# A change to a kernel

A Trainium2 kernel in raw Bass. Each change is traced through the code before it is run; then its result is given, and at the end why.

## The inputs

From the reference program:

~~~python
D_MODEL = 1024
BATCH = 1
SEQ = 256
DEPTH = 2
A_HEADS = 4
A_DK = 64
A_DV = 64
B_HEADS = 8
B_GROUPS = 2
B_HPG = B_HEADS // B_GROUPS
B_DH = 64
C_HEADS = 4
C_DH = 64
MIX_WIDTH = A_HEADS * A_DV + B_HEADS * B_DH + C_HEADS * C_DH
D_FF = 4 * D_MODEL
ROPE_THETA = 500000.0
ROT_DIM = B_DH // 4
EPS = 1e-6
NEG_BIG = -1e30
POS_BIG = 1e30
TINY = 1e-30
HGRN_CHUNK = 64
CMP_BLOCK = 32
CMP_STRIDE = 16
CMP_HIDDEN = 128
SEL_BLOCK = 64
SEL_TOPK = 16
WINDOW = 512
NSA_QBLOCK = 64
FOX_QBLOCK = 128
IN_SPLIT = (
    A_HEADS * A_DK, A_HEADS * A_DK, A_HEADS * A_DV, A_HEADS * A_DV,
    B_HEADS * B_DH,
    B_GROUPS * B_DH, B_GROUPS * B_DH,
    B_GROUPS * B_DH, B_GROUPS * B_DH,
    B_GROUPS * B_DH, B_GROUPS * B_DH,
    3 * B_HEADS,
    C_HEADS * C_DH, C_HEADS * C_DH, C_HEADS * C_DH, C_HEADS,
)
IN_WIDTH = sum(IN_SPLIT)
CTX_LEN = 256
GRID_W = 64
HALF = 0.5
D_FF_2 = 2816
N_ADA = 9
CONV_CH = 384
CONV_K = 31
N_HEADS = 8
Q_LORA = 384
KV_LORA = 256
QK_NOPE = 64
def setup_inputs(seed=0):
    out = dict(first_inputs(seed))
    for name, value in second_inputs(seed + 1).items():
        if name != "x":
            out[name + "_2"] = value
    return out
def setup_inputs(seed=0):
    import zlib
    import numpy as np
    out = dict(_drawn_inputs(seed))
    spreads = {}
    factors = {'norm1_g': 2.701,
     'hgrn_lb_logits': 4.128,
     'hgrn_onorm_g': 7.458,
     'nsa_qn_g': 8.0,
     'nsa_kn_g': 8.0,
     'nsa_cmp_pos': 8.0,
     'fox_qn_g': 8.0,
     'fox_kn_g': 8.0,
     'fox_fb': 54.104,
     'ctx_2': 8.0,
     'c_ctx_2': 3.484,
     'b_ada_2': 5.036,
     'g_ffn1_2': 8.0,
     'g_mix_2': 8.0,
     'b_dw_2': 63.257,
     'ln_g_conv_2': 64.0,
     'ln_b_conv_2': 64.0,
     'b_pw_conv_2': 50.68,
     'g_qnorm_2': 8.0,
     'w_uq_2': 4.855,
     'g_kvnorm_2': 8.0,
     'b_fourier_2': 57.067,
     'b_bgate_2': 41.358,
     'g_ffn2_2': 8.0,
     'g_final_2': 7.745}
    for name, (base, spread) in spreads.items():
        noise = np.random.default_rng([zlib.crc32(name.encode()), seed]).standard_normal(out[name].shape)
        drawn = base * np.exp(spread * noise) if base else spread * noise
        out[name] = jnp.asarray(drawn.astype(out[name].dtype))
    for name, factor in factors.items():
        out[name] = (out[name] * factor).astype(out[name].dtype)
    return out
~~~

## The kernel

This version passes the check below. Parts that the changes do not touch are left out, as marked.

~~~python
from contextlib import ExitStack
import numpy as np
import concourse.bass as bass
from concourse import mybir
F32 = mybir.dt.float32
U32 = mybir.dt.uint32
F32R = mybir.dt.float32r
ALU = mybir.AluOpType
ACT = mybir.ActivationFunctionType
AX_X = mybir.AxisListType.X
P = 128
D = 1024
KT = D // P
T = 256
TT = T // P
DEPTH = 2
# ... lines 17 to 26 left out
FF2 = 22
# ... lines 28 to 37 left out
class Product:
    def __init__(self, chunk, group, n, tiles, split, split0):
        self.chunk, self.group, self.n, self.tiles, self.cpg = chunk, group, n, tiles, len(tiles)
        self.split, self.split0 = split, split0
class Segment:
    def __init__(self, pattern, chunk, times, at):
        self.pattern, self.chunk, self.times, self.at = pattern, chunk, times, at
class Group:
    def __init__(self, m, at, i, per):
        self.m, self.at, self.i, self.per = m, at, i, per
class Unit:
    def __init__(self, kind, tt, h=0, g=0, hh=0, tile0=0, first=True, last=True):
        self.kind, self.tt, self.h, self.g, self.hh, self.tile0 = kind, tt, h, g, hh, tile0
        self.first, self.last, self.lo = first, last, hh * DH
SLOTS = 4
SLOT_TILES = 8
def stream_plan():
    plan, chunk, group, split0 = {}, 0, 0, 0
    order = []
    for l in range(DEPTH):
        order += [("in_t", l, 18, (8,), ()), ("in_a", l, 7, (8,), ()), ("cmp", l, 2, (8,) * 4, ()),
# ... lines 59 to 70 stand in the diff
        split0 += n * len(split)
        if name not in ("ada", "uv"):
            group += n
    return plan
PLAN = stream_plan()
def period(chunks):
    return next(n for n in range(2, 2 * SLOTS + 1, 2) if n * chunks % SLOTS == 0)
def segments():
    out, seen, pos = [], {}, 0
    for lin in PLAN.values():
        pattern = lin.tiles if len(set(lin.tiles)) > 1 else lin.tiles[:1]
        times = lin.n * lin.cpg // len(pattern)
        if out and out[-1].pattern == pattern:
            out[-1].times += times
        else:
            out.append(Segment(pattern, pos, times, dict(seen)))
        for w in pattern:
            seen[w] = seen.get(w, 0) + times
        pos += times * len(pattern)
# ... lines 90 to 98 left out
    at, out = 0, {}
# ... lines 100 to 111 left out
def shape_constants():
# ... lines 113 to 171 left out
    row, col = np.repeat(np.arange(T // 64), 64), np.tile(np.arange(64), T // 64)
    ang = np.concatenate([row[None] * inv[:, None]] * 2 + [col[None] * inv[:, None]] * 2, 0).astype(np.float32)
# ... lines 174 to 179 left out
        for name, (at, n) in at_of.items():
# ... lines 181 to 214 left out
        for name, (at, n) in at_of.items():
# ... lines 216 to 218 left out
def tiles(w):
# ... lines 220 to 228 left out
def pack_stream(a):
# ... lines 230 to 237 left out
    for l in range(DEPTH):
        w = a["w_in"][l]
        for lo, hi in ((256, 512), (0, 256), (1792, 1920), (2048, 2176), (1024, 1536), (2328, 2840),
                       (1536, 1792), (768, 1024)):
            halves(tiles(w[:, lo:hi]), 8)
        halves(tiles(np.concatenate([w[:, 2304:2328], w[:, 3096:3100]], 1)), 8)
        for lo, hi in ((512, 768), (1920, 2048), (2176, 2304), (2840, 3096)):
            halves(tiles(w[:, lo:hi]), 8)
        for which in range(2):
            t = a["nsa_cmp_w1"][l, which].reshape(CMP_L, DH, P).transpose(1, 0, 2)
# ... lines 248 to 250 left out
        halves(tiles(a["w_ada_2"][l]), 8)
        halves(tiles(a["w_o"][l]), 8)
        halves(tiles(a["w_up"][l]), 8)
        halves(tiles(a["w_down"][l]), 8)
# ... lines 255 to 258 left out
    for l in range(DEPTH):
        pairs(tiles(a["w1_ffn1_2"][l]), tiles(a["w3_ffn1_2"][l]))
        halves(tiles(a["w2_ffn1_2"][l]), 8)
        w = a["w_in_2"][l]
        pairs(tiles(w[:, 0:384]), tiles(w[:, 384:768]))
        halves(tiles(w[:, 1152:1408]), 8)
        halves(tiles(place(w[:, 1408:1440], NOPE)), 8)
        halves(tiles(w[:, 768:1152]), 8)
        halves(tiles(w[:, 1440:1952]), 8)
        uq = a["w_uq_2"][l].reshape(384, QH, QK)
        ukv = a["w_ukv_2"][l].reshape(256, QH, NOPE + 64)
        for h in range(QH):
            halves(tiles(place(uq[:, h], 0)), 3)
        for h in range(QH):
            halves(tiles(place(ukv[:, h, :NOPE], 0)), 2)
        v = ukv[:, :, NOPE:].reshape(2, P, 4, P).transpose(1, 0, 2, 3)
        put(v.reshape(P, 8, P))
        gate = tiles(a["w_bgate_2"][l])
        pw, four, om = (tiles(a[n][l]) for n in ("w_pw_conv_2", "w_fourier_2", "w_o_mla_2"))
# ... lines 278 to 280 left out
        halves(tiles(a["w_out_2"][l]), 8)
        pairs(tiles(a["w1_ffn2_2"][l]), tiles(a["w3_ffn2_2"][l]))
        halves(tiles(a["w2_ffn2_2"][l]), 8)
# ... lines 284 to 286 left out
class Semaphores:
    def __init__(self, sem):
# ... lines 289 to 295 left out
        self.normed = sem("normed")
# ... lines 297 to 350 left out
        self.c_ms = sem("c_ms")
        self.c_rs = sem("c_rs")
        self.c_n = sem("c_n")
        self.q_rot = sem("q_rot")
        self.q_done = sem("q_done")
        self.kr_rot = sem("kr_rot")
        self.kr_done = sem("kr_done")
        self.v_done = sem("v_done")
        self.f_mm = sem("f_mm")
        self.f_sb = sem("f_sb")
        self.sig_g = sem("sig_g")
        self.silu = sem("silu")
        self.padded = sem("padded")
        self.final = sem("final")
        self.ada_row = sem("ada_row")
        self.ada_t = sem("ada_t")
        self.ada_out = sem("ada_out")
        self.w_hi = sem("w_hi")
        self.w_lo = sem("w_lo")
# ... lines 370 to 375 stand in the diff
        def sb(name, shape, dt=F32):
            at = free[0]
            free[0] += -(-4 * int(np.prod(shape[1:])) // 32) * 32
            assert free[0] <= nc.sbuf_usable_end, name
            return nc.alloc_sbuf_tensor_at(name, shape, dt, offset=at)
        def sem(name):
            return stack.enter_context(nc.semaphore(name))
        ring = sb("ring", [P, SLOTS, SLOT_TILES * P])
        w_hi = sb("w_hi", [P, 2, SLOT_TILES * P], F32R)
        w_lo = sb("w_lo", [P, 2, SLOT_TILES * P], F32R)
        res = sb("res", [P, KT, 2 * T])
        hn_hi = sb("hn_hi", [P, KT, 2 * T], F32R)
        hn_lo = sb("hn_lo", [P, KT, 2 * T], F32R)
        hid = sb("hid", [P, FF2 * 2 * T])
        work = sb("work", [P, 14336])
        con0 = sb("con0", [P, CONST_SETS[0][1]])
        con12 = sb("con12", [P, max(CONST_SETS[1][1], CONST_SETS[2][1])])
        par0 = sb("par0", [P, PARAM_SETS[0][1]])
        par12 = sb("par12", [P, max(PARAM_SETS[1][1], PARAM_SETS[2][1])])
# ... lines 395 to 398 left out
        hid2 = hid[:, :].rearrange("p (m t) -> p m t", t=2 * T)
        sq = work[:, 4096:8192].rearrange("p (m t) -> p m t", t=2 * T)
        bank = [stack.enter_context(nc.psum_tensor(f"bank{b}", [P, 512], F32)) for b in range(8)]
# ... lines 402 to 415 left out
        limit = sum(x.n * x.cpg for x in PLAN.values()) if 2 in blocks else PLAN["ffn1", 0].chunk
# ... lines 417 to 473 left out
        def turns(eng, lin, tail=0):
            per = period(lin.cpg)
            first = per if lin.chunk < SLOTS else 0
            end = (lin.n - tail) // per
            if end - first // per < 2:
                for m in range(lin.n):
                    yield Group(m, m, 0, per)
                return
            for m in range(first):
                yield Group(m, m, 0, per)
            with eng.Fori(first // per, end) as i:
                for j in range(per):
                    yield Group(i * per + j, j, i, per)
            for m in range(end * per, lin.n):
                yield Group(m, m, 0, per)
# ... lines 489 to 494 left out
        def split_number(lin, g, j):
            return lin.split0 + g.at * len(lin.split) + j + g.i * (g.per * len(lin.split))
        def split_high(act, lin, g, j):
            n_split = len(lin.split)
            at = Group(g.m, g.at + j // n_split, g.i, g.per)
            c = lin.split[j % n_split]
            slot, number = slot_of(lin, at, c), split_number(lin, g, j)
            even = (lin.split0 + g.at * n_split + j) % 2
            wait_weights(act, lin, at, c)
            if not (isinstance(number, int) and number < 2):
                act.wait_ge(s.lo_used, number)
            w = lin.tiles[c] * P
            act.activation(w_hi[:, even, 0:w], ring[:, slot, 0:w], ACT.Copy).then_inc(s.w_hi, 1)
        def split_low(eng, lin, g, j):
            n_split = len(lin.split)
            at = Group(g.m, g.at + j // n_split, g.i, g.per)
            c = lin.split[j % n_split]
            slot = slot_of(lin, at, c)
            even = (lin.split0 + g.at * n_split + j) % 2
            number = split_number(lin, g, j)
            eng.wait_ge(s.w_hi, number + 1)
            w = lin.tiles[c] * P
            eng.tensor_tensor(w_lo[:, even, 0:w], ring[:, slot, 0:w], w_hi[:, even, 0:w].bitcast(F32),
                              ALU.subtract).then_inc(s.w_lo, 1)
        def first_split(split, eng, lin):
            split(eng, lin, Group(0, 0, 0, period(lin.cpg)), 0)
        def splits_ahead(split, eng, lin, g, following=None):
            n_split = len(lin.split)
            for j in range(1, n_split + 1):
                if not isinstance(g.m, int) or g.m * n_split + j < lin.n * n_split:
                    split(eng, lin, g, j)
            if following is not None and isinstance(g.m, int) and g.m == lin.n - 1:
# ... lines 527 to 546 stand in the diff
        def wait_banks(pe, lin, g):
            before = (lin.group + g.at) // 2 + g.i * (g.per // 2)
            if not (isinstance(before, int) and before == 0):
                pe.wait_ge(drained[parity(lin, g)], before)
        def wait_products(eng, lin, g):
            c = lin.cpg - 1
            eng.wait_ge(used[slot_of(lin, g, c)], turn_of(lin, g, c) + 1)
        def wait_drained(eng, lin, m):
            n = lin.group + m
            eng.wait_ge(drained[n % 2], n // 2 + 1)
        def wait_all_drained(eng, lin):
            for m in range(max(lin.n - 2, 0), lin.n):
                wait_drained(eng, lin, m)
        cs = conds[:, :].rearrange("p (k c) -> p k c", c=2)
        ADA_QUADS = 72 // 4
        def modulation(l):
            return mods[:, l, :].rearrange("p (n k c) -> p n k c", n=9, k=8)
        def ada_bank(l, q):
            return bank[1 + 2 * ((ADA_QUADS * l + q) % 2)]
        def ada_pe(pe, l, step):
            lin = PLAN["ada", l]
            for m in range(2 * step, min(2 * step + 2, lin.n)):
# ... lines 569 to 572 left out
                for k in range(KT):
                    mm = pe.matmul(ada_bank(l, q)[0:2, (m % 4) * P:(m % 4 + 1) * P], cs[:, k, :],
                                   ring[:, slot_of(lin, g, 0), k * P:(k + 1) * P], start=(k == 0), stop=(k == KT - 1))
# ... lines 576 to 582 left out
        def ada_act(act, l, step):
            q = (step - 2) // 2
            if step % 2 == 0 and 0 <= q < ADA_QUADS:
# ... lines 586 to 589 left out
                act.activation(ada_row[0:2, :], ada_bank(l, q)[0:2, :], ACT.Copy).then_inc(s.ada_row, 1)
# ... lines 591 to 601 left out
        OUT_LINS = [(a, l) for l in range(DEPTH) for a in ("wo", "down")] + [
            (a, l) for l in range(DEPTH) for a in ("ffn1_out", "mix_out", "ffn2_out")]
        def norm_width(n):
            return T if n < 2 * DEPTH or n >= LAST_NORM - 1 else 2 * T
        def is_split(n):
            return 2 * DEPTH <= n < LAST_NORM - 1
        def norm_act(act, n):
            w = norm_width(n)
# ... lines 610 to 613 left out
            if is_split(n):
                l, which = divmod(n - 2 * DEPTH, 3)
                for k in range(KT):
                    act.wait_ge(s.norm_value, KT * (n - 2 * DEPTH) + k + 1)
                    for c in range(w // T):
                        t = slice(c * T, (c + 1) * T)
                        last = act.activation(hn_hi[:, k, t], sq[:, k, t], ACT.Identity,
                                              bias=modulation(l)[:, SHIFT[which], k, c:c + 1])
                    last.then_inc(s.norm_hi, 1)
        def norm_pe(pe, n):
            w = norm_width(n)
            pe.wait_ge(s.squares, KT * (n + 1))
            pe.matmul(bank[7][:, 0:w], ones_d, sumsq[:, 0:w], start=True, stop=True).then_inc(s.mean_sq, 1)
        def norm_low(dve, n, k):
            w = norm_width(n)
            dve.wait_ge(s.norm_hi, KT * (n - 2 * DEPTH) + k + 1)
            l, which = divmod(n - 2 * DEPTH, 3)
            for c in range(w // T):
                t = slice(c * T, (c + 1) * T)
# ... lines 633 to 640 stand in the diff
            for tt in range(TT):
                for g in range(2):
                    for hh in range(2):
                        tile0 = 2 * g
                        for kind in ("cmp", "slc", "win"):
                            out.append(Unit(kind, tt, g=g, hh=hh, tile0=tile0,
                                                       first=kind == "cmp", last=kind == "win"))
                for hh in range(2):
                    out.append(Unit("fox", tt, hh=hh))
            base, obase = l * len(out), l * sum(x.last for x in out)
            o = 0
            for n, x in enumerate(out):
                x.u, x.o, x.l = base + n, obase + o, l
                x.keys = N_CMP if x.kind == "cmp" else T
                o += x.last
            return out
        N_UNITS1 = DEPTH * len(units_block1(0))
        N_OUTS1 = DEPTH * sum(x.last for x in units_block1(0))
        def scores(x):
# ... lines 660 to 662 left out
        def unit_scores(pe, x):
# ... lines 664 to 667 left out
            for j in range(2):
                if x.kind == "mla":
                    pass
                dst = scores(x)[:, j * x.keys:(j + 1) * x.keys]
                if x.kind == "fox":
                    mm = pe.matmul(dst, qkn[rows, 6 + j, q0:q0 + P], qkn[rows, 8 + j, :], start=True, stop=False)
                    for st in range(TT):
                        mm = pe.matmul(dst, fa[:, st, 2 * j + x.hh, q0:q0 + P], gtk[:, st, :],
                                       start=False, stop=(st == TT - 1))
                else:
                    key = kcb[rows, x.g * N_CMP:(x.g + 1) * N_CMP] if x.kind == "cmp" else \
                        kd[rows, x.g, 0 if x.kind == "slc" else 1, :]
                    mm = pe.matmul(dst, qr[rows, x.tile0 + j, q0:q0 + P], key, start=True, stop=True)
# ... lines 681 to 693 left out
        def unit_values(pe, x):
# ... lines 695 to 698 left out
            for j in range(2):
                dst = bank[7][head_cols(x), j * P:(j + 1) * P]
                for k in range(kt):
# ... lines 702 to 707 left out
                    mm = pe.matmul(dst, v, p_t, start=(x.first and j == 0 and k == 0),
# ... lines 709 to 719 left out
        def unit_mask(dve, x):
# ... lines 721 to 725 left out
            dst = sm[:, x.u % 2, 0:n].rearrange("p (j k) -> p j k", j=2)
# ... lines 727 to 730 left out
            dve.scalar_tensor_tensor(out=dst, in0=src, scalar=1.0 if x.kind == "fox" else DH ** -0.5, in1=add,
                                     op0=ALU.mult, op1=ALU.add)
            dve.drain()
            dve.tensor_reduce(mx[:, 2 * (x.u % 2):2 * (x.u % 2) + 2], dst, AX_X, ALU.max)
# ... lines 735 to 737 left out
        def unit_norm(dve, x):
# ... lines 739 to 753 left out
            if x.kind != "fox":
                br = ("cmp", "slc", "win").index(x.kind)
# ... lines 756 to 780 left out
        def unit_copy(act, x):
# ... lines 782 to 786 left out
            act.activation(pt[0:kw, x.u % 2, 0:n], bank[6][0:kw, 0:n], ACT.Copy).then_inc(s.att_c, 1)
        def unit_out(act, x):
# ... lines 789 to 793 left out
            act.activation(mixt[head_cols(x), m0:m0 + 2, t0:t0 + P],
                           bank[7][head_cols(x), 0:2 * P].rearrange("p (j q) -> p j q", j=2),
                           ACT.Copy).then_inc(s.att_o, 1)
# ... lines 797 to 813 left out
        def hg_pe(pe, l):
# ... lines 815 to 835 left out
            for kt in range(2):
                for hh in range(2):
                    rows, c0 = slice(hh * DH, hh * DH + DH), 128 + (2 * kt + hh) * DH
                    for tt in range(TT):
                        dst = bank[4][rows, kt * T + tt * P:kt * T + (tt + 1) * P]
                        pe.matmul(dst, vtok[:, tt, c0:c0 + DH], scores_hg[:, hh, kt * 2 + tt, :],
                                  start=True, stop=(tt == 0), skip_group_check=True)
                        if tt == 1:
                            mm = pe.matmul(dst, vtok[:, 0, c0:c0 + DH], scores_far[:, hh, kt, :],
# ... lines 845 to 851 left out
        def hg_dve(dve, l):
# ... lines 853 to 885 left out
            for n, L in enumerate(steps):
                ada_dve(dve, l, MIX_STEPS + n)
                dve.drain()
                if L is None:
                    take(n - 1)
                    continue
                if L == "far":
# ... lines 893 to 895 left out
                    dve.tensor_tensor(e[:, :, 0, :], end(0), v[:, :, 0, :], ALU.subtract)
                    dve.tensor_tensor(e[:, :, 1, :], end(1), v[:, :, 1, :], ALU.subtract)
# ... lines 898 to 901 left out
                else:
# ... lines 903 to 905 left out
                    dve.tensor_tensor(el, mid, gl, ALU.subtract)
                    if L == HG_CHUNK:
                        dve.tensor_copy(er, gr).then_inc(s.hg_g, 1)
                    else:
                        dve.tensor_tensor(er, gr, mid, ALU.subtract).then_inc(s.hg_g, 1)
# ... lines 911 to 913 left out
                if L == "far":
                    kl, ql = [t.rearrange("p (k h t) -> p k h t", k=2, h=2)[:, :, i, :] for t, i in ((kc, 0), (q8, 1))]
                    eh = ee.rearrange("p (k h t) -> p k h t", k=2, h=2)
                    dst = qk.rearrange("p (k h t) -> p k h t", k=2, h=2)
                    el, er, dl, dr = eh[:, :, 0, :], eh[:, :, 1, :], dst[:, :, 0, :], dst[:, :, 1, :]
# ... lines 919 to 925 left out
            dve.scalar_tensor_tensor(out=gg, in0=bank[4][:, :], scalar=param(f"onorm@{l}"), in1=ee,
                                     op0=ALU.mult, op1=ALU.mult)
            dve.tensor_tensor(sg, proj_b[:, 16 * T:18 * T], sga, ALU.mult)
            dve.drain()
            dve.tensor_tensor(mix_b[:, 0:2 * T], gg, sg, ALU.mult).then_inc(s.mixa, 1)
        def hg_act(act, l):
            act.wait_ge(s.hg_f, l + 1)
            act.activation(ee, ee, ACT.Ln)
            act.activation(gg, gg, ACT.Ln).then_inc(s.hg_ln, 1)
            for n in range(HG_STEPS - 1):
                ada_act(act, l, MIX_STEPS + n)
                u = l * (HG_STEPS - 1) + n
                act.wait_ge(s.hg_g, u + 1)
                act.activation(ee, ee, ACT.Exp).then_inc(s.hg_e, 1)
            act.wait_ge(s.hg_o, l + 1)
            act.activation(ee, bank[4][:, :], ACT.Square).then_inc(s.hg_osq, 1)
            act.wait_ge(s.hg_oms, l + 1)
            act.activation(qk, bank[5][:, :], ACT.Ln, bias=eps_col)
            act.drain()
# ... lines 945 to 951 stand in the diff
                if g.at == 0 and c == 0:
                    wait_normed(pe, norm, k)
                mm = pe.matmul(dst, ring[:, slot_of(lin, g, c), k * P:(k + 1) * P], sq[:, k, 0:w],
                               start=(k == 0), stop=(k == KT - 1))
            mm.then_inc(used[slot_of(lin, g, c)], 1)
        def dense_t(pe, lin, norm):
            w = norm_width(norm)
# ... lines 959 to 967 stand in the diff
                                   x(row), start=(row == 0), stop=(row == last))
                    row += 1
                mm.then_inc(used[slot_of(lin, g, c)], 1)
        def block1_pe(pe, l):
            norm_pe(pe, 2 * l)
            dense_t(pe, PLAN["in_t", l], 2 * l)
            lin = PLAN["in_a", l]
            for g in turns(pe, lin):
                wait_banks(pe, lin, g)
                wait_weights(pe, lin, g, 0)
                for tt in range(TT):
                    q = slice(tt * P, (tt + 1) * P)
                    for k in range(KT):
                        mm = pe.matmul(bank[2 * parity(lin, g)][:, q], sq[:, k, q],
                                       ring[:, slot_of(lin, g, 0), k * P:(k + 1) * P],
                                       start=(k == 0), stop=(k == KT - 1))
                mm.then_inc(used[slot_of(lin, g, 0)], 1)
            pe.wait_ge(s.hn_sq, l + 1)
# ... lines 986 to 1000 left out
            for g in turns(pe, lin):
                wait_banks(pe, lin, g)
                pe.wait_ge(s.blocks, 2 * l + g.m + 1)
                for c in range(4):
                    wait_weights(pe, lin, g, c)
                    for i in range(8):
                        mm = pe.matmul(bank[2 * parity(lin, g)][:, 0:2 * N_CMP],
# ... lines 1008 to 1031 left out
            for g in turns(pe, lin):
                wait_banks(pe, lin, g)
                wait_weights(pe, lin, g, 0)
                for k in range(KT):
                    mm = pe.matmul(bank[2 * parity(lin, g)][:, 0:T], ring[:, slot_of(lin, g, 0), k * P:(k + 1) * P],
                                   mixt[:, k, :], start=(k == 0), stop=(k == KT - 1))
# ... lines 1038 to 1042 left out
            for g in turns(pe, lin):
                wait_banks(pe, lin, g)
                hidden_product(pe, lin, g, lambda k: hid1[:, k, :], T)
        def block1_act(act, l):
            norm_act(act, 2 * l)
            lin = PLAN["in_t", l]
            for g in turns(act, lin, tail=2):
                wait_products(act, lin, g)
                act.activation(proj[:, g.m, :], bank[2 * parity(lin, g)][:, 0:T],
                               ACT.Copy).then_inc(drained[parity(lin, g)], 1)
            lin = PLAN["in_a", l]
            for g in turns(act, lin, tail=2):
                wait_products(act, lin, g)
                act.activation(vtok[:, :, g.m * P:(g.m + 1) * P],
                               bank[2 * parity(lin, g)][:, 0:T].rearrange("p (t c) -> p t c", t=TT),
                               ACT.Copy).then_inc(drained[parity(lin, g)], 1)
# ... lines 1059 to 1075 left out
            for g, dst in zip(turns(act, lin), (hk, hv)):
                wait_products(act, lin, g)
                act.activation(dst, bank[2 * parity(lin, g)][:, 0:2 * N_CMP],
                               ACT.Gelu_apprx_tanh).then_inc(drained[parity(lin, g)], 1)
# ... lines 1080 to 1089 left out
            for g in turns(act, lin, tail=2):
                wait_products(act, lin, g)
                q = parity(lin, g)
# ... lines 1093 to 1095 left out
            if l == DEPTH - 1 and 2 in blocks:
                first_split(split_high, act, PLAN["ffn1", 0])
        def norm1_dve(dve, n, gain):
            dve.wait_ge(s.rstd, n + 1)
            for k in range(KT):
                dve.scalar_tensor_tensor(out=sq[:, k, 0:T], in0=res[:, k, 0:T], scalar=gain[:, k:k + 1],
                                         in1=rstd[:, 0:T], op0=ALU.mult, op1=ALU.mult).then_inc(s.normed, 1)
        def square(dve, k, c0, c1):
            dve.tensor_tensor(sq[:, 0, c0:c1], res[:, k, c0:c1], res[:, k, c0:c1], ALU.mult)
            dve.drain()
            return dve.tensor_tensor(sumsq[:, c0:c1], sumsq[:, c0:c1], sq[:, 0, c0:c1], ALU.add)
        def add_to_residual(dve, lin, following, context=False):
            dve.drain()
            dve.memset(sumsq, 0.0)
            dve.drain()
            if context:
                for k in range(KT):
                    square(dve, k, T, 2 * T)
                    dve.drain()
            for g in turns(dve, lin, tail=2):
                split_following(dve, lin, g, following)
                wait_products(dve, lin, g)
                dve.tensor_tensor(res[:, g.m, 0:T], bank[2 * parity(lin, g)][:, 0:T], res[:, g.m, 0:T],
                                  ALU.add).then_inc(drained[parity(lin, g)], 1)
# ... lines 1120 to 1126 stand in the diff
            wait_drained(dve, PLAN["in_a", l], 0)
            for tt in range(TT):
                dve.tensor_tensor(lx[:, 4 * tt:4 * tt + 4], vtok[:, tt, 24:28], param(f"fb@{l}"), ALU.add)
            dve.drain()
            dve.tensor_scalar(lz, lx, 0.0, None, ALU.min)
            dve.tensor_scalar(ly, lx, -1.0, None, ALU.mult)
            dve.drain()
            dve.tensor_tensor(lx, lx, ly, ALU.max).then_inc(s.fox_in, 1)
            dve.tensor_copy(qkg, param(f"qkg@{l}"))
            dve.drain()
            dve.tensor_scalar(qkg[:, 6:8], qkg[:, 6:8], DH ** -0.5, None, ALU.mult)
            dve.drain()
            dve.wait_ge(s.hn_rs, l + 1)
            for j in range(10):
                last = dve.scalar_tensor_tensor(out=qkn[:, j, :], in0=proj[:, 4 + j, :], scalar=qkg[:, j:j + 1],
                                                in1=sqh[:, j, :], op0=ALU.mult, op1=ALU.mult)
            last.then_inc(s.qkn, 1)
            dve.drain()
            cos2 = cos.unsqueeze(1).broadcast_to([P, 2, T])
# ... lines 1146 to 1163 left out
            dve.tensor_tensor(lf, lz, ly, ALU.subtract)
# ... lines 1165 to 1189 left out
            add_to_residual(dve, PLAN["down", l], PLAN["ffn1", 0] if last and 2 in blocks else None, context=last)
# ... lines 1191 to 1281 left out
        def latent_copy(act, x):
            act.wait_ge(s.att_t, x.u + 1)
            act.wait_ge(s.att_v, x.u - 1)
            act.activation(pt[:, x.u % 2, :], bank[6][:, :], ACT.Copy).then_inc(s.att_c, 1)
        def latent_out(act, x):
            act.wait_ge(s.att_v, x.u + 1)
            rows = slice((x.h % 2) * DH, (x.h % 2) * DH + DH) if x.heads == 1 else slice(0, P)
            act.activation(att[rows, x.h // 2, x.tt * P:(x.tt + 1) * P], bank[7][rows, 0:P],
                           ACT.Copy).then_inc(s.att_o, 1)
        def gated_norm_dve(dve, l, which):
            n = 2 * DEPTH + 3 * l + which
            w = norm_width(n)
            mod = modulation(l)
            dve.wait_ge(s.rstd, n + 1)
            if is_split(n):
                for k in range(KT):
                    for c in range(w // T):
                        t = slice(c * T, (c + 1) * T)
                        last = dve.scalar_tensor_tensor(out=sq[:, k, t], in0=res[:, k, t], scalar=gs[:, which, k, c:c + 1],
# ... lines 1301 to 1304 left out
                norm_low(dve, n, KT - 1)
                return
            for k in range(KT):
                dve.tensor_tensor(sq[:, k, 0:w], res[:, k, 0:w], rstd[:, 0:w], ALU.mult)
                dve.drain()
                for c in range(w // T):
                    last = dve.tensor_scalar(sq[:, k, c * T:(c + 1) * T], sq[:, k, c * T:(c + 1) * T],
                                             gs[:, which, k, c:c + 1], mod[:, SHIFT[which], k, c:c + 1],
                                             ALU.mult, ALU.add)
                last.then_inc(s.normed, 1)
        def gated_add(dve, l, lin, which, w, following, w_next):
# ... lines 1316 to 1319 left out
            for g in turns(dve, lin, tail=2):
                split_following(dve, lin, g, following)
                wait_products(dve, lin, g)
                for c in range(w // T):
                    t = slice(c * T, (c + 1) * T)
                    last = dve.scalar_tensor_tensor(out=res[:, g.m, t], in0=bank[2 * parity(lin, g)][:, t],
                                                    scalar=mod[:, GATE[which], g.m, c:c + 1], in1=res[:, g.m, t],
                                                    op0=ALU.mult, op1=ALU.add)
                last.then_inc(drained[parity(lin, g)], 1)
                dve.drain()
                square(dve, g.m, 0, w_next).then_inc(s.squares, 1)
        def ffn_pe(pe, l, which):
            n = 2 * DEPTH + 3 * l + which
            w = norm_width(n)
            lin = PLAN["ffn1" if which == 0 else "ffn2", l]
            norm_pe(pe, n)
            gated_pair(pe, lin, n, w)
            wait_all_drained(pe, lin)
            lin = PLAN["ffn1_out" if which == 0 else "ffn2_out", l]
            for g in turns(pe, lin):
                wait_banks(pe, lin, g)
                hidden_product(pe, lin, g, lambda k: hid2[:, k, 0:w], w)
        def gated_pair(pe, lin, n, w):
            for g in turns(pe, lin):
                wait_banks(pe, lin, g)
                for c in range(2):
                    input_product(pe, lin, g, c, bank[2 * parity(lin, g) + c][:, 0:w], n, w)
        def ffn_act(act, l, which):
            n = 2 * DEPTH + 3 * l + which
            norm_act(act, n)
            lin = PLAN["ffn1" if which == 0 else "ffn2", l]
            for g in turns(act, lin, tail=2):
                splits_ahead(split_high, act, lin, g)
# ... lines 1353 to 1360 stand in the diff
            return PLAN["ffn1", l + 1] if l < DEPTH - 1 else None
        def ffn_dve(dve, l, which):
            w = norm_width(2 * DEPTH + 3 * l + which)
            gated_norm_dve(dve, l, which)
            lin = PLAN["ffn1" if which == 0 else "ffn2", l]
            before = FF2 * (2 * l + which // 2)
            out = PLAN["ffn1_out" if which == 0 else "ffn2_out", l]
            for g in turns(dve, lin, tail=2):
                splits_ahead(split_low, dve, lin, g)
                wait_products(dve, lin, g)
                dve.wait_ge(s.silu, g.m + (before + 1))
# ... lines 1372 to 1377 stand in the diff
            first = [(1, c, tt, gp) for c in range(seqs(l)) for tt in range(TT) for gp in range(2)]
            steps = first + [(2, g, 0, 0) for g in range(G4)]
            u0 = sum(len(fourier_steps(i)) for i in range(l))
            return [(u0 + n,) + x for n, x in enumerate(steps)]
        def fourier_pe(pe, l):
            wait_all_drained(pe, PLAN["lat_in", l])
            for u, stage, a, tt, gp in fourier_steps(l):
                b = bank[4 + u % 2]
                if u >= 2:
                    pe.wait_ge(s.f_sb, u - 1)
                if stage == 1:
                    for j in range(2):
                        mm = pe.matmul(b[:, j * T:(j + 1) * T],
                                       z[:, 6 + 2 * gp + j, a * T + tt * P:a * T + (tt + 1) * P], dft_c,
                                       start=True, stop=True)
                else:
                    if a == 0:
                        pe.wait_ge(s.f_sb, u)
                    for c in range(seqs(l)):
# ... lines 1397 to 1401 left out
        def fourier_act(act, l):
            for u, stage, a, tt, gp in fourier_steps(l):
                act.wait_ge(s.f_mm, u + 1)
                b = bank[4 + u % 2]
                if stage == 1:
                    act.activation(f1[:, a, tt, 2 * gp:2 * gp + 2, :], b[:, :].rearrange("p (g c) -> p g c", g=2),
                                   ACT.Copy).then_inc(s.f_sb, 1)
                else:
                    act.activation(four[:, a, 0:seqs(l) * T], b[:, 0:seqs(l) * T], ACT.Copy).then_inc(s.f_sb, 1)
        BRANCHES = (("mrg_conv", 3, 0), ("mrg_four", 4, 16), ("mrg_mla", 4, 8))
        def branch_pe(pe, l, b, g):
# ... lines 1413 to 1417 left out
            for k in range(kt):
                if k == 0:
                    wait_weights(pe, lin, g, 0)
                mm = pe.matmul(bank[2 * parity(lin, g)][:, 0:w], ring[:, slot_of(lin, g, 0), k * P:(k + 1) * P],
                               src[:, k, 0:w], start=(k == 0), stop=(k == kt - 1))
            mm.then_inc(used[slot_of(lin, g, 0)], 1)
            input_product(pe, lin, g, 1, bank[2 * parity(lin, g) + 1][:, 0:w], 2 * DEPTH + 3 * l + 1, w)
        def after_branch(l, b):
            return PLAN[BRANCHES[b + 1][0], l] if b < 2 else None
        def branch_act(act, l, b, g):
# ... lines 1428 to 1431 left out
            splits_ahead(split_high, act, lin, g, after_branch(l, b))
            wait_products(act, lin, g)
            act.activation(tmp2[:, parity(lin, g), 0:w], bank[2 * parity(lin, g) + 1][:, 0:w], ACT.Sigmoid,
                           bias=bias[:, g.m + tile0, :]).then_inc(s.sig_g, 1)
        def branch_dve(dve, l, b, g):
            w = seqs(l) * T
            lin = PLAN[BRANCHES[b][0], l]
            q = parity(lin, g)
            splits_ahead(split_low, dve, lin, g, after_branch(l, b))
            dve.wait_ge(s.sig_g, g.m + (KT * (3 * l + b) + 1))
# ... lines 1442 to 1445 left out
            dst = mrg[:, g.m, 0:w] if b == 0 else tmp4[q][:, 0:w]
            one = dve.scalar_tensor_tensor(out=dst, in0=bank[2 * q][:, 0:w], scalar=bias, in1=tmp2[:, q, 0:w],
# ... lines 1448 to 1454 left out
        def between_units(branch, eng, l, n):
            if 0 <= n < 2 * KT:
                branch(eng, l, n // KT, Group(n % KT, n % KT, 0, period(2)))
        def block2_pe(pe, l):
# ... lines 1459 to 1466 left out
            for m in range(lin.n):
                g, wg = Group(m, m, 0, lin.n), 2 * T if m < 3 else w
                wait_banks(pe, lin, g)
                input_product(pe, lin, g, 0, bank[2 * parity(lin, g)][:, 0:wg], n + 1, wg)
# ... lines 1471 to 1486 left out
            for g in turns(pe, lin):
                wait_banks(pe, lin, g)
                wait_weights(pe, lin, g, 0)
                for k in range(3):
                    mm = pe.matmul(bank[2 * parity(lin, g)][:, 0:w], ring[:, slot_of(lin, g, 0), k * P:(k + 1) * P],
# ... lines 1492 to 1498 left out
            for g in turns(pe, lin):
                wait_banks(pe, lin, g)
                wait_weights(pe, lin, g, 0)
                for k in range(2):
                    mm = pe.matmul(bank[2 * parity(lin, g)][:, :], ring[:, slot_of(lin, g, 0), k * P:(k + 1) * P],
# ... lines 1504 to 1508 left out
            for g in turns(pe, lin):
# ... lines 1510 to 1536 left out
            for g in turns(pe, PLAN["mrg_mla", l]):
# ... lines 1538 to 1540 left out
            for g in turns(pe, lin):
                wait_banks(pe, lin, g)
                wait_weights(pe, lin, g, 0)
                for k in range(KT):
                    mm = pe.matmul(bank[2 * parity(lin, g)][:, 0:w], ring[:, slot_of(lin, g, 0), k * P:(k + 1) * P],
                                   mrg[:, k, 0:w], start=(k == 0), stop=(k == KT - 1))
                mm.then_inc(used[slot_of(lin, g, 0)], 1)
            ffn_pe(pe, l, 2)
        def block2_act(act, l):
# ... lines 1550 to 1554 left out
            for g in turns(act, lin, tail=2):
                splits_ahead(split_high, act, lin, g, PLAN["lat_in", l])
                wait_products(act, lin, g)
                act.activation(tmp2[:, parity(lin, g), 0:w], bank[2 * parity(lin, g) + 1][:, 0:w],
                               ACT.Sigmoid).then_inc(s.cv_in, 1)
            lin = PLAN["lat_in", l]
            for g in range(lin.n):
                g = Group(g, g, 0, period(1))
                splits_ahead(split_high, act, lin, g)
                wait_products(act, lin, g)
                wg = 2 * T if g.m < 3 else w
                act.activation(z[:, g.m, 0:wg], bank[2 * parity(lin, g)][:, 0:wg],
                               ACT.Copy).then_inc(drained[parity(lin, g)], 1)
# ... lines 1568 to 1581 left out
            for g in turns(act, lin):
                wait_products(act, lin, g)
                act.activation(q2[:, g.m, 0:w], bank[2 * parity(lin, g)][:, 0:w],
                               ACT.Copy).then_inc(drained[parity(lin, g)], 1)
# ... lines 1586 to 1594 left out
            for g in turns(act, lin):
                wait_products(act, lin, g)
                for tt in range(4):
                    act.activation(v2[:, tt, :], bank[4 + tt][:, :], ACT.Copy).then_inc(s.v_done, 1)
            units = units_block2(l)
            first_split(split_high, act, PLAN["mrg_conv", l])
# ... lines 1601 to 1608 left out
            for g in turns(act, PLAN["mrg_mla", l], tail=2):
                branch_act(act, l, 2, g)
            if PLAN["ffn2", l].split:
                first_split(split_high, act, PLAN["ffn2", l])
            ffn_act(act, l, 2)
        def block2_dve(dve, l):
# ... lines 1615 to 1619 left out
            for i, name in enumerate(("g1", "gm", "g2")):
                dve.scalar_tensor_tensor(out=gs[:, i, :, :], in0=mod[:, SCALE[i], :, :], scalar=1.0,
                                         in1=param(f"{name}@@{l}").unsqueeze(2).broadcast_to([P, KT, 2]),
# ... lines 1623 to 1630 left out
            for g in turns(dve, lin, tail=2):
                splits_ahead(split_low, dve, lin, g)
                wait_products(dve, lin, g)
                dve.wait_ge(s.cv_in, CT * l + g.m + 1)
                dve.tensor_tensor(cvp[:, g.m, 0:seqs(l), PAD:PAD + T], both(bank[2 * parity(lin, g)], w),
                                  both(tmp2[:, parity(lin, g), :], w), ALU.mult).then_inc(drained[parity(lin, g)], 1)
            taps = param(f"dw@@{l}").rearrange("p (m k) -> p m k", k=CONV_K)
            dve.drain()
            for k in range(CONV_K):
                for m in range(CT):
                    src = cvp[:, m, 0:seqs(l), k:k + T]
                    dst = both(cvo[:, m, :], w)
                    if k == 0:
                        last = dve.tensor_scalar(dst, src, taps[:, m, 0:1], param(f"bdw@@{l}")[:, m:m + 1],
                                                 ALU.mult, ALU.add)
                    else:
                        last = dve.scalar_tensor_tensor(out=dst, in0=src, scalar=taps[:, m, k:k + 1], in1=dst,
# ... lines 1648 to 1660 left out
            for k in range(CT):
                last = dve.tensor_tensor(cvo[:, k, 0:w], cvo[:, k, 0:w], bank[4][:, 0:w], ALU.subtract)
# ... lines 1663 to 1677 left out
            for g in turns(dve, lin):
                wait_products(dve, lin, g)
                dve.tensor_tensor(k2[:, g.m, :], bank[2 * parity(lin, g)][:, :], z[:, 2, :],
                                  ALU.add).then_inc(drained[parity(lin, g)], 1)
            for u in range(4):
                dve.wait_ge(s.q_rot, 4 * l + u + 1)
                dst = q2[:, 2 * u:2 * u + 2, 0:T]
                b = both(bank[4 + u % 2], 2 * T)
                t3 = both(tmp3[:, 0, :], 2 * T)
                dve.tensor_tensor(dst, dst, mcos.unsqueeze(1).broadcast_to([P, 2, T]), ALU.mult)
                dve.tensor_tensor(t3, b, msin.unsqueeze(1).broadcast_to([P, 2, T]), ALU.mult)
                dve.drain()
                dve.tensor_tensor(dst, dst, t3, ALU.add).then_inc(s.q_done, 1)
                dve.drain()
            units = units_block2(l)
            first_split(split_low, dve, PLAN["mrg_conv", l])
# ... lines 1694 to 1699 left out
            for g in turns(dve, PLAN["mrg_mla", l], tail=2):
                branch_dve(dve, l, 2, g)
            gated_add(dve, l, PLAN["mix_out", l], 1, w, PLAN["ffn2", l] if PLAN["ffn2", l].split else None,
                      norm_width(2 * DEPTH + 3 * l + 2))
            ffn_dve(dve, l, 2)
        def pad_pool(pool, l):
            wait_all_drained(pool, PLAN["ffn1_out", l])
# ... lines 1707 to 1711 left out
        def _(sp):
            for seg in SEGMENTS:
# ... lines 1714 to 1718 left out
                def load(k, at, i):
                    for c, w in enumerate(seg.pattern):
                        chunk = seg.chunk + at * n_pat + c
                        slot, turn = chunk % SLOTS, chunk // SLOTS + i * (per * n_pat // SLOTS)
                        if not (isinstance(turn, int) and turn == 0):
                            sp.wait_ge(used[slot], turn)
                        number = k * seg.pattern.count(w) + (seg.at.get(w, 0) + seg.pattern[:c].count(w))
                        sp.dma_start(ring[:, slot, 0:w * P], streams[w][number]).then_inc(landed[slot], 16)
# ... lines 1727 to 1739 left out
            sp.wait_ge(s.final, KT)
# ... lines 1741 to 1776 left out
        def _(dve):
# ... lines 1778 to 1785 left out
            dve.tensor_tensor(lb[:, 0:2], a, lb_u[:, 0:2], ALU.subtract)
            dve.tensor_tensor(lb[:, 2:4], b, lb_u[:, 0:2], ALU.subtract).then_inc(s.lb, 1)
# ... lines 1788 to 1795 left out
            dve.tensor_tensor(lb_t[:, 0:2], lb[:, 0:2], lb[:, 0:2], ALU.subtract)
            dve.tensor_tensor(lb_t[:, 2:4], lb[:, 0:2], lb[:, 2:4], ALU.add)
            dve.drain()
            dve.tensor_tensor(lb_t[:, 2:4], lb_t[:, 2:4], lb[:, 0:2], ALU.subtract)
# ... lines 1800 to 1802 left out
            for l in range(DEPTH):
                if l == 0:
                    dve.wait_ge(s.x_in, 16)
                    for k in range(KT):
# ... lines 1807 to 1809 left out
            if 2 in blocks:
# ... lines 1811 to 1813 left out
                for k in range(KT):
                    dve.scalar_tensor_tensor(out=sq[:, k, 0:T], in0=res[:, k, 0:T], scalar=param("gfin")[:, k:k + 1],
                                             in1=rstd[:, 0:T], op0=ALU.mult, op1=ALU.mult).then_inc(s.final, 1)
            else:
                dve.drain()
                for k in range(KT):
                    dve.tensor_copy(sq[:, k, 0:T], res[:, k, 0:T]).then_inc(s.final, 1)
        @block.gpsimd
        def _(pool):
# ... lines 1823 to 1825 left out
            if 2 in blocks:
                for l in range(DEPTH):
                    pad_pool(pool, l)
                    for g in turns(pool, PLAN["lat_in", l]):
                        split_low(pool, PLAN["lat_in", l], g, 0)
def kernel(**inputs):
# ... lines 1832 to 1846 left out
    out_cm = nc.dram_tensor("out_cm", (P, KT, T), F32, kind="ExternalOutput").ap()
# ... lines 1848 to 1850 left out
~~~

## The check

Each version is built for the chip and then run in the instruction-level simulator with its race detector on. The run must end, and the outputs must be finite and agree with the reference within bounds. A version can fail by a data race, a semaphore race, a deadlock, NaN or inf, wrong values, a read of memory that it has not written, or a refusal by the build. The simulator fills memory that was never written with NaN and refuses most reads of bytes that still belong to an earlier tile. The race detector takes semaphore waits and drains, with what follows from them, as order. Queue order serves between TensorE's matmuls and transposes, except in the row-tile case below; on another engine it does not order a compute instruction's write after an earlier compute instruction's read, whatever the distance. It also counts as data races, when nothing orders them, two engines on one PSUM bank and 32-partition quadrant, reads included; two matmuls from different row tiles of one tiling mode into one bank and quadrant; and two Pool instructions in which different Q7 cores both read or both write the same 16 partitions, the cores being counted from each operand's start partition. A wait on an engine's compute instruction covers its earlier compute instructions. Most reads of SBUF or PSUM bytes last written under another tensor's name are refused, padding included.

## Change 1, to the kernel above

~~~diff
--- before.py
+++ after.py
@@ -59,12 +59,12 @@
                   ("ada", l, 72, (8,), ()), ("wo", l, 8, (8,), ()),
                   ("up", l, FF1, (8,), ()), ("down", l, 8, (8,) * 4, ())]
     for l in range(DEPTH):
-        order += [("ffn1", l, FF2, (8, 8), (0, 1)), ("ffn1_out", l, 8, (8, 8, 6), ()),
+        order += [("ffn1", l, FF2, (8, 8), (0, 1)), ("ffn1_out", l, 8, (8, 8, 6), (1,)),
                   ("conv_in", l, CT, (8, 8), (0, 1)), ("lat_in", l, 10, (8,), (0,)),
                   ("uq", l, QH, (3,), ()), ("uk", l, QH, (2,), ()), ("uv", l, 1, (8,), ()),
                   ("mrg_conv", l, 8, (3, 8), (1,)), ("mrg_four", l, 8, (4, 8), (1,)), ("mrg_mla", l, 8, (4, 8), (1,)),
                   ("mix_out", l, 8, (8,), ()), ("ffn2", l, FF2, (8, 8), (0, 1) if l < DEPTH - 1 else ()),
-                  ("ffn2_out", l, 8, (8, 8, 6), ())]
+                  ("ffn2_out", l, 8, (8, 8, 6), (1,) if l < DEPTH - 1 else ())]
     for name, l, n, tiles, split in order:
         plan[name, l] = Product(chunk, group, n, tiles, split, split0)
         chunk += n * len(tiles)
@@ -370,6 +370,9 @@
         self.lo_used = sem("lo_used")
         self.norm_value = sem("norm_value")
         self.norm_hi = sem("norm_hi")
+        self.hid_hi = sem("hid_hi")
+        self.hid_lo = sem("hid_lo")
+        self.split_normed = sem("split_normed")
 def kernel_program(nc, streams, consts, params, x_cm, ctx_cm, out_cm, blocks=(1, 2)):
     with ExitStack() as stack:
         free = [-(-nc.sbuf_base // 32) * 32]
@@ -527,20 +530,22 @@
                 first_split(split, eng, following)
         def wait_split(pe, lin, g, c):
             pe.wait_ge(s.w_lo, split_number(lin, g, lin.split.index(c)) + 1)
-        def split_product(pe, lin, g, c, dst, norm, w):
+        def split_product(pe, lin, g, c, dst, wait_part, w, start=True, stop=True):
             wait_split(pe, lin, g, c)
             number = lin.split0 + g.at * len(lin.split) + lin.split.index(c)
             n = lin.tiles[c]
             for k in range(n):
-                if g.at == 0 and c == 0:
-                    wait_normed(pe, norm, k)
-                mm = pe.matmul(dst, w_lo[:, number % 2, k * P:(k + 1) * P], hn_hi[:, k, 0:w], start=(k == 0),
-                               stop=False)
+                if g.at == 0:
+                    wait_part(0, k)
+                mm = pe.matmul(dst, w_lo[:, number % 2, k * P:(k + 1) * P], hn_hi[:, k, 0:w],
+                               start=(start and k == 0), stop=False)
             mm.then_inc(s.lo_used, 1)
             for k in range(n):
                 high = w_hi[:, number % 2, k * P:(k + 1) * P]
                 pe.matmul(dst, high, hn_hi[:, k, 0:w], start=False, stop=False)
-                mm = pe.matmul(dst, high, hn_lo[:, k, 0:w], start=False, stop=(k == n - 1))
+                if g.at == 0:
+                    wait_part(1, k)
+                mm = pe.matmul(dst, high, hn_lo[:, k, 0:w], start=False, stop=(stop and k == n - 1))
             mm.then_inc(used[slot_of(lin, g, c)], 1)
         def parity(lin, g):
             return (lin.group + g.at) % 2
@@ -633,8 +638,9 @@
                 last = dve.scalar_tensor_tensor(out=hn_lo[:, k, t], in0=sq[:, k, t],
                                                 scalar=modulation(l)[:, SHIFT[which], k, c:c + 1],
                                                 in1=hn_hi[:, k, t].bitcast(F32), op0=ALU.add, op1=ALU.subtract)
-            last.then_inc(s.normed, 1)
+            last.then_inc(s.split_normed, 1)
         def wait_normed(pe, n, k):
+            n = n if n < 2 * DEPTH else 2 * DEPTH
             pe.wait_ge(s.normed, KT * n + k + 1)
         def units_block1(l):
             out = []
@@ -945,7 +951,10 @@
             act.activation(ee, qk, ACT.Exp, scale=-0.5).then_inc(s.hg_ors, 1)
         def input_product(pe, lin, g, c, dst, norm, w):
             if lin.split:
-                split_product(pe, lin, g, c, dst, norm, w)
+                def wait_part(part, k):
+                    if c == 0:
+                        pe.wait_ge((s.norm_hi, s.split_normed)[part], KT * (norm - 2 * DEPTH) + k + 1)
+                split_product(pe, lin, g, c, dst, wait_part, w)
                 return
             wait_weights(pe, lin, g, c)
             for k in range(KT):
@@ -959,9 +968,17 @@
             for g in turns(pe, lin):
                 wait_banks(pe, lin, g)
                 input_product(pe, lin, g, 0, bank[2 * parity(lin, g)][:, 0:w], norm, w)
+        def hid_split_number(lin):
+            return [x for x in PLAN.values() if x.split and x.tiles == lin.tiles].index(lin)
         def hidden_product(pe, lin, g, x, w):
             last, row = sum(lin.tiles) - 1, 0
             for c in range(lin.cpg):
+                if c in lin.split:
+                    split_product(pe, lin, g, c, bank[2 * parity(lin, g)][:, 0:w],
+                                  lambda part, k: pe.wait_ge((s.hid_hi, s.hid_lo)[part], KT * hid_split_number(lin) + k + 1),
+                                  w, start=False, stop=False)
+                    row += lin.tiles[c]
+                    continue
                 wait_weights(pe, lin, g, c)
                 for k in range(lin.tiles[c]):
                     mm = pe.matmul(bank[2 * parity(lin, g)][:, 0:w], ring[:, slot_of(lin, g, c), k * P:(k + 1) * P],
@@ -1120,7 +1137,9 @@
                 dve.drain()
                 square(dve, g.m, 0, T).then_inc(s.squares, 1)
         def split_following(dve, lin, g, following):
-            if following and isinstance(g.m, int) and g.m == lin.n - 1:
+            if lin.split:
+                splits_ahead(split_low, dve, lin, g, following)
+            elif following and isinstance(g.m, int) and g.m == lin.n - 1:
                 first_split(split_low, dve, following)
         def block1_dve(dve, l):
             norm1_dve(dve, 2 * l, param(f"norm1@{l}"))
@@ -1353,8 +1372,16 @@
                 act.wait_ge(used[slot_of(lin, g, 0)], turn_of(lin, g, 0) + 1)
                 act.activation(tmp2[:, parity(lin, g), 0:norm_width(n)],
                                bank[2 * parity(lin, g)][:, 0:norm_width(n)], ACT.Silu).then_inc(s.silu, 1)
-            if after_ffn(l, which):
-                first_split(split_high, act, after_ffn(l, which))
+            out = PLAN["ffn1_out" if which == 0 else "ffn2_out", l]
+            if not out.split:
+                return
+            first_split(split_high, act, out)
+            wait_drained(act, lin, 2 * KT - 1)
+            for k in range(KT):
+                act.activation(hn_hi[:, k, 0:norm_width(n)], hid2[:, KT + k, 0:norm_width(n)],
+                               ACT.Copy).then_inc(s.hid_hi, 1)
+            for g in turns(act, out, tail=2):
+                splits_ahead(split_high, act, out, g, after_ffn(l, which))
         def after_ffn(l, which):
             if which == 0:
                 return PLAN["conv_in", l]
@@ -1372,6 +1399,12 @@
                 q = parity(lin, g)
                 dve.tensor_tensor(hid2[:, g.m, 0:w], bank[2 * q + 1][:, 0:w], tmp2[:, q, 0:w],
                                   ALU.mult).then_inc(drained[q], 1)
+            if out.split:
+                first_split(split_low, dve, out)
+                for k in range(KT):
+                    dve.wait_ge(s.hid_hi, KT * hid_split_number(out) + k + 1)
+                    dve.tensor_tensor(hn_lo[:, k, 0:w], hid2[:, KT + k, 0:w], hn_hi[:, k, 0:w].bitcast(F32),
+                                      ALU.subtract).then_inc(s.hid_lo, 1)
             n = 2 * DEPTH + 3 * l + which
             gated_add(dve, l, out, which, w, after_ffn(l, which), norm_width(n + 1))
         def fourier_steps(l):
~~~

### Trace

1. The diff, hunk by hunk.
- Plan: `ffn1_out` gains split `(1,)`, and `ffn2_out` gains it for l < DEPTH-1. Each adds 8 split numbers.
- Semaphores: `hid_hi`, `hid_lo`, `split_normed` are added.
- `split_product`: takes `wait_part`, `start`, `stop`. Touches `w_hi`, `w_lo`, `hn_hi`, `hn_lo`, and increments `lo_used` and `used`.
- `norm_low` increments `split_normed`; `wait_normed` clamps n to 2*DEPTH.
- `input_product`: supplies waits on `norm_hi` and `split_normed` for c == 0.
- `hidden_product`: chunk 1 goes through `split_product` into bank 0 or 2.
- `split_following`: a split lin calls `splits_ahead(split_low, ...)`.
- `ffn_act`: high split of chunk 1, copies of `hid2[:, 8..15]` into `hn_hi`, then splits ahead.
- `ffn_dve`: first low split, then `hn_lo` from `hid2` minus `hn_hi`.

2. Split numbers. `split0 += n * len(split)` counts in plan order. For l = 0: `ffn1` takes 0..43, `ffn1_out` 44..51, `conv_in` starts at 52. With one split per group, `splits_ahead` at group m makes number 44+m+1. At m = 7 it calls `first_split` for `conv_in`, number 52. ACT and DVE both start with `first_split(..., out)`, so both produce number 44 once. The sequences agree.

3. Normed counting. Norms 0..3 give 32 increments of `normed`. Norms 4..8 are split and now increment `split_normed`, waited as KT*(norm-4)+k+1. Norm 9 (`ffn2`, l = 1) has no split and waits for `normed` at 8*4+k+1 = 33..40, which `gated_norm_dve` supplies after 32. In `mrg_*` the split chunk is c = 1, so no wait is made; norm 5 was already waited for at `conv_in` earlier on the same PE queue. Counting closes.

4. Are high parts read before written? The low-weight matmuls need `hn_hi` only, waited as part 0; the `hn_lo` matmul is preceded by `wait_part(1, k)`. Both use k for k = 0..7. Closes.

5. `hid_split_number`: lins with split and tiles (8, 8, 6) are `ffn1_out` 0, `ffn2_out` 0, `ffn1_out` 1, giving 0, 1, 2. ACT and DVE each increment 8 times per such lin, so thresholds 1..8, 9..16, 17..24 match. Closes.

6. Accumulation in `hidden_product`. Chunk 0 starts at row 0. Chunk 1 passes `start=False, stop=False`, and row goes 8 to 16. Chunk 2 ends at row 21 = `last` with stop. The Trainium skill says a matmul without the first flag adds where the bit is set; chunk 0 set the same columns. The split covers rows 8..15, and the copies read `hid2[:, KT + k]`. The values agree.

7. Deadlock over ring and split buffers? At out group m, ACT needs lo_used >= 44+m+1, made by the low half of PE group m. PE group m needs w_lo of number 44+m, made one step before. The slot of chunk 3(m+1)+1 needs chunk 3m used, which PE finishes first. DVE makes low split m+1 before waiting for products of m; that needs w_hi of m+1, which needs only the low half of group m. No cycle.

8. `hn_hi` is now written by ACT for a second purpose. Its last earlier readers are the matmuls of `ffn1` group 21, the last group. In `gated_pair` PE runs c = 0, then c = 1. Each `split_product` runs 8 low matmuls, `mm.then_inc(s.lo_used, 1)`, then 16 high matmuls that read `hn_hi[:, k, 0:w]` and `hn_lo`, then `mm.then_inc(used[...], 1)`. Group 21, c = 1 is split number 43. Is its high half finished before ACT overwrites `hn_hi`?

9. The waits on ACT in that stretch, for l = 0, `ffn1`.
- In the loop at g = 21: `act.wait_ge(used[slot_of(lin, g, 0)], ...)` covers chunk 0 only, split 42.
- `first_split(split_high, act, out)`: `act.wait_ge(s.lo_used, number)` with number 44. The 44th increment is on the last low matmul of number 43; the high half follows it on the queue and is not covered.
- `wait_weights` for `ffn1_out` chunk 1: its ring slot was freed by the chunk four earlier. Chunks -1, -2, -3 relative to `out.chunk` are g21 c1, g21 c0, g20 c1, so landing requires g20 c1 only.
- `wait_drained(act, lin, 2 * KT - 1)` is group 15. DVE drained it after its own products; it says nothing about group 21.

10. Could another chain cover it? `drained` for groups 20 and 21 is incremented by DVE after `wait_products`, which waits for c = 1, but ACT does not wait for those values. The preceding Silu of group 21 needs chunk 0 only. The `splits_ahead` calls at g = 21 make number 43 itself, so they wait only for lo_used 43. No wait orders the high matmuls of number 43 before the first `act.activation(hn_hi[:, k, ...], hid2[:, KT + k, ...], ACT.Copy)`. PE reads `hn_hi[:, 0..7, 0:512]` in 16 matmuls while ACT may write the same bytes from k = 0 on. That is a read by PE and a write by ACT, unordered.

11. The timing side: ACT has the split copy of 1024 columns after lo_used 44 before the first hidden copy, while PE needs 16 matmuls of 512 columns. Either may be ahead, but the detector takes only waits and drains as order, so the overlap does not have to occur in time.

12. The same question for `hn_lo` on DVE. DVE's loop runs `wait_products` for g = 21 with c = 1, so all 16 high matmuls are finished before DVE writes `hn_lo`. That closes.

13. The reverse direction: the next norm's writes to `hn_hi` follow `norm_value`, which DVE gives after `rstd`, itself after the squares of all out groups, each after `wait_products` of the last chunk. PE reads of the hidden parts are finished. Closes.

14. ACT reading `hid2[:, 8..15]`: DVE's write of group 15 carries the waited increment, and earlier groups precede it on DVE. Closes. `w_hi` buffer 44 % 2 = 0 was last used by number 42, whose high half precedes number 43's low half. Closes.

15. Weighing: the arithmetic, semaphore counts and PSUM flags hold. The fault is the overwrite of `hn_hi` after a wait on group 15 and on a low half only, while the high half of group 21, c = 1 still reads it. It is met at the first `ffn1` of block 2, and no wait orders it on any schedule. The forecast is a data race between ACT and PE on `hn_hi`.

Verdict before the run: it fails with a data race (chance of passing: 5 in 100).

### Result

The version failed with a data race.

~~~text
RaceCondition: Single-core race (core 0)
WRITE(hn_hi_53) without proper synchronization with prior op READ(hn_hi_53) which is PE instruction #4856, but this WRITE is only synchronized with PE instructions through #4855.
Prior Instruction I-4963 :  PE Matmult out=[dt.float32@bank3_set:[[512, 128], [1, 512]]] in=[dt.float32r@hn_hi_53_set:[[4096, 128], [1, 512]], dt.float32r@w_hi_50_set+1024:[[2048, 128], [1, 128]]] start_tensor_calc=False stop_tensor_calc=False tile_size=(128, 128) tile_position=(0, 0) 
Current Instruction I-10284 : ACT Activation wait:S[drained1]>=83 out=[dt.float32r@hn_hi_53_set:[[4096, 128], [1, 512]]] in=[dt.float32@hid_55_set+4096:[[11264, 128], [1, 512]], 0, 1, 0] func=ActivationFunctionType.Copy  update:S[hid_hi]++1
~~~

## Trying a fix

Steps 8 to 10: PE #4856 (`bank3`, `w_hi` +1024) is split 43's first high matmul; ACT's order reaches #4855, and `drained1` >= 83 is group 15. ACT must wait for group 21's drain, whose DVE predecessor waits for chunk 1 and which also covers `hid2`.

~~~diff
--- before.py
+++ after.py
@@ -1377,5 +1377,5 @@
                 return
             first_split(split_high, act, out)
-            wait_drained(act, lin, 2 * KT - 1)
+            wait_drained(act, lin, lin.n - 1)
             for k in range(KT):
                 act.activation(hn_hi[:, k, 0:norm_width(n)], hid2[:, KT + k, 0:norm_width(n)],
~~~

The new threshold is 86 on `drained1`, from group 171. DVE gives it after `wait_products`, so every high matmul is over before ACT writes `hn_hi`. DVE reaches it without `hid_hi`, so no cycle arises, and the next increment follows ACT's copies. A hidden second fault remains the risk, chiefly in the mixed fp32 and float32r accumulation; the other orders recounted hold, so passing is likely. Chance of passing: 87 in 100.

The patched version passed the check.

The run confirms that one longer wait removes the race, with no second fault behind it; the patched version was not run on a chip. It cures the fault. ACT needs only PE's last chunk 1 product beside group 15's drain, so the patch gives up any overlap of the first hidden copy with DVE's multiply for group 21. The same line serves all three split out products. No other printed place needs mending.

## Why change 1 failed

The deciding rule is the checker's: only waits and drains, with what follows from them, order two engines. `lo_used` is raised by the last of the 8 low matmuls in `split_product`, before its 16 high ones, so a wait on it never reaches that call's high matmuls. Before the change ACT wrote `hn_hi` only in `norm_act`, behind `norm_value`. The Trainium skill, in "Trainium Architecture — The Big Picture", calls unsynchronised concurrent access to the same memory a real hazard, so a chip could read overwritten operands.

The trace in hindsight. The forecast was right, for the right cause: steps 9 and 10 decided it.

One step is false in a count. Step 10 says that PE reads `hn_hi` "in 16 matmuls"; of the 16 high-half matmuls, 8 read `hn_hi` and 8 read `hn_lo`.

Step 13 rests partly on left-out lines, likely those that increment `norm_value`. The pass of the patched version, with one changed wait, settles for the simulator the doubts on split numbers, `hid_hi` counts, deadlock and accumulation in steps 2 to 7 and 12 to 14.

To carry over. When a change gives an operand buffer a second writer, find the last earlier accesses of that buffer on each engine, reads and writes, and check that the writer's waits, with what follows from them, reach them. Here a counter raised partway through a split product, and a wait on the group that made the source data, both stop short of PE's last read.
